# Moving the expert gate from the per-seat result rows to the per-token scatter add in the MoE part of the trunk kernel

A Trainium2 kernel in raw Bass, reviewed for correctness before it was run.

## The reference

~~~python
import math
import jax, jax.numpy as jnp
from jax import lax
import numpy as np
D_MODEL = 1024
BATCH = 1
SEQ = 256
DEPTH = 2
N_HEADS = 8
HEAD_DIM = 64
V_HEAD_DIM = 2 * HEAD_DIM
ATTN_QK_W = N_HEADS * 2 * HEAD_DIM
ATTN_V_W = N_HEADS * V_HEAD_DIM
Q_BLOCK = 128
CONV_W = 1024
CONV_K = 3
NUM_BUCKETS = 32
MAX_DISTANCE = 128
FF_DENSE = 2816
N_EXPERTS = 8
TOP_K = 2
FF_EXPERT = 3584
RMS_EPS = 1e-6
IN_W = 2 * ATTN_QK_W + ATTN_V_W + 3 * CONV_W + 2 * D_MODEL
N_DENSE_LAYERS = (DEPTH + 1) // 2
N_MOE_LAYERS = DEPTH // 2
kernel_name = "hybrid_diffattn_shortconv_moe_trunk"
def lambda_init_fn(layer_idx):
    return 0.8 - 0.6 * math.exp(-0.3 * layer_idx)
def rmsnorm(x, g):
    xf = x.astype(jnp.float32)
    y = xf * lax.rsqrt(jnp.mean(xf * xf, axis=-1, keepdims=True) + RMS_EPS)
    return (y * g.astype(jnp.float32)).astype(x.dtype)
def t5_causal_bucket(dist):
    max_exact = NUM_BUCKETS // 2
    is_small = dist < max_exact
    d = jnp.maximum(dist, 1).astype(jnp.float32)
    large = max_exact + (jnp.log(d / max_exact) / math.log(MAX_DISTANCE / max_exact)
                         * (NUM_BUCKETS - max_exact)).astype(jnp.int32)
    large = jnp.minimum(large, NUM_BUCKETS - 1)
    return jnp.where(is_small, dist, large)
def diff_attention(q, k, v, bias_dist, lam, lam_init, subln_g):
    B, S = q.shape[0], q.shape[1]
    nblk = S // Q_BLOCK
    scale = HEAD_DIM ** -0.5
    qb = q.reshape(B, nblk, Q_BLOCK, N_HEADS, 2, HEAD_DIM).swapaxes(0, 1)
    kf = k.astype(jnp.float32)
    vf = v.astype(jnp.float32)
    kpos = jnp.arange(S, dtype=jnp.int32)
    g = subln_g.astype(jnp.float32) * (1.0 - lam_init)
    def one_block(args):
        blk, qblk = args
        qpos = blk * Q_BLOCK + jnp.arange(Q_BLOCK, dtype=jnp.int32)
        dist = qpos[:, None] - kpos[None, :]
        bias = bias_dist[:, jnp.maximum(dist, 0)]
        s = jnp.einsum('bqhmd,bkhmd->bhmqk', qblk.astype(jnp.float32) * scale, kf)
        s = s + bias[None, :, None]
        s = jnp.where(dist >= 0, s, -jnp.inf)
        p = jax.nn.softmax(s, axis=-1)
        w = p[:, :, 0] - lam * p[:, :, 1]
        o = jnp.einsum('bhqk,bkhe->bqhe', w, vf)
        o = o * lax.rsqrt(jnp.mean(o * o, axis=-1, keepdims=True) + RMS_EPS) * g
        return o
    out = lax.map(one_block, (jnp.arange(nblk, dtype=jnp.int32), qb))
    return out.swapaxes(0, 1).reshape(B, S, ATTN_V_W).astype(q.dtype)
def short_gated_conv(h, gate_b, gate_c, conv_w):
    u = gate_c * h
    up = jnp.pad(u, ((0, 0), (CONV_K - 1, 0), (0, 0)))
    S = h.shape[1]
    y = conv_w[0] * up[:, 0:S] + conv_w[1] * up[:, 1:S + 1] + conv_w[2] * up[:, 2:S + 2]
    return gate_b * y
def swiglu(h, w_gu, w_down):
    gu = h @ w_gu
    g, u = jnp.split(gu, 2, axis=-1)
    return (jax.nn.silu(g) * u) @ w_down
def moe_swiglu(h, router_w, w_gu, w_down):
    B, S, D = h.shape
    xf = h.reshape(B * S, D)
    logits = (xf @ router_w).astype(jnp.float32)
    top_v, top_i = lax.top_k(logits, TOP_K)
    gates = jax.nn.softmax(top_v, axis=-1)
    cw = jnp.sum(jax.nn.one_hot(top_i, N_EXPERTS, dtype=jnp.float32) * gates[..., None], axis=1)
    cw = cw.astype(h.dtype)
    out = jnp.zeros_like(xf)
    for e in range(N_EXPERTS):
        out = out + cw[:, e:e + 1] * swiglu(xf, w_gu[e], w_down[e])
    return out.reshape(B, S, D)
def setup_inputs(seed: int = 0) -> dict:
    key = jax.random.key(seed)
    ks = jax.random.split(key, 17)
    f32 = jnp.float32
    nrm = lambda k, shape, s: (jax.random.normal(k, shape, f32) * s)
    x = jax.random.normal(ks[0], (BATCH, SEQ, D_MODEL), f32)
    rel_bias = nrm(ks[1], (NUM_BUCKETS, N_HEADS), 0.5)
    mix_norm_g = 1.0 + nrm(ks[2], (DEPTH, D_MODEL), 0.02)
    w_in = nrm(ks[3], (DEPTH, D_MODEL, IN_W), D_MODEL ** -0.5)
    lam_qk = nrm(ks[4], (DEPTH, 4, HEAD_DIM), 0.1)
    subln_g = 1.0 + nrm(ks[5], (DEPTH, V_HEAD_DIM), 0.02)
    conv_w = nrm(ks[6], (DEPTH, CONV_K, CONV_W), CONV_K ** -0.5)
    w_o_attn = nrm(ks[7], (DEPTH, ATTN_V_W, D_MODEL), ATTN_V_W ** -0.5)
    w_o_conv = nrm(ks[8], (DEPTH, CONV_W, D_MODEL), CONV_W ** -0.5)
    w_o = nrm(ks[9], (DEPTH, D_MODEL, D_MODEL), D_MODEL ** -0.5)
    ffn_norm_g = 1.0 + nrm(ks[10], (DEPTH, D_MODEL), 0.02)
    dense_w_gate_up = nrm(ks[11], (N_DENSE_LAYERS, D_MODEL, 2 * FF_DENSE), D_MODEL ** -0.5)
    dense_w_down = nrm(ks[12], (N_DENSE_LAYERS, FF_DENSE, D_MODEL), FF_DENSE ** -0.5)
    router_w = nrm(ks[13], (N_MOE_LAYERS, D_MODEL, N_EXPERTS), D_MODEL ** -0.5)
    expert_w_gate_up = nrm(ks[14], (N_MOE_LAYERS, N_EXPERTS, D_MODEL, 2 * FF_EXPERT), D_MODEL ** -0.5)
    expert_w_down = nrm(ks[15], (N_MOE_LAYERS, N_EXPERTS, FF_EXPERT, D_MODEL), FF_EXPERT ** -0.5)
    final_norm_g = 1.0 + nrm(ks[16], (D_MODEL,), 0.02)
    return {"x": x, "rel_bias": rel_bias, "mix_norm_g": mix_norm_g, "w_in": w_in,
            "lam_qk": lam_qk, "subln_g": subln_g, "conv_w": conv_w,
            "w_o_attn": w_o_attn, "w_o_conv": w_o_conv, "w_o": w_o,
            "ffn_norm_g": ffn_norm_g, "dense_w_gate_up": dense_w_gate_up,
            "dense_w_down": dense_w_down, "router_w": router_w,
            "expert_w_gate_up": expert_w_gate_up, "expert_w_down": expert_w_down,
            "final_norm_g": final_norm_g}
def reference(x, rel_bias, mix_norm_g, w_in, lam_qk, subln_g, conv_w, w_o_attn, w_o_conv, w_o,
              ffn_norm_g, dense_w_gate_up, dense_w_down, router_w, expert_w_gate_up,
              expert_w_down, final_norm_g):
    B, S, D = x.shape
    dists = jnp.arange(S, dtype=jnp.int32)
    bias_dist = rel_bias.astype(jnp.float32)[t5_causal_bucket(dists)].T
    offs = np.cumsum([ATTN_QK_W, ATTN_QK_W, ATTN_V_W, CONV_W, CONV_W, CONV_W, D_MODEL]).tolist()
    for l in range(DEPTH):
        h = rmsnorm(x, mix_norm_g[l])
        z = h @ w_in[l]
        q, k, v, ch, cb, cc, ga, gc = jnp.split(z, offs, axis=-1)
        q = q.reshape(B, S, N_HEADS, 2, HEAD_DIM)
        k = k.reshape(B, S, N_HEADS, 2, HEAD_DIM)
        v = v.reshape(B, S, N_HEADS, V_HEAD_DIM)
        lq = lam_qk[l].astype(jnp.float32)
        lam_init = lambda_init_fn(l)
        lam = jnp.exp(jnp.sum(lq[0] * lq[1])) - jnp.exp(jnp.sum(lq[2] * lq[3])) + lam_init
        a = diff_attention(q, k, v, bias_dist, lam, lam_init, subln_g[l])
        c = short_gated_conv(ch, cb, cc, conv_w[l])
        merged = jax.nn.sigmoid(ga) * (a @ w_o_attn[l]) + jax.nn.sigmoid(gc) * (c @ w_o_conv[l])
        x = x + merged @ w_o[l]
        h = rmsnorm(x, ffn_norm_g[l])
        if l % 2 == 0:
            f = swiglu(h, dense_w_gate_up[l // 2], dense_w_down[l // 2])
        else:
            f = moe_swiglu(h, router_w[l // 2], expert_w_gate_up[l // 2], expert_w_down[l // 2])
        x = x + f
    return rmsnorm(x, final_norm_g)
_drawn_inputs = setup_inputs
def setup_inputs(seed=0):
    import zlib
    import numpy as np
    out = dict(_drawn_inputs(seed))
    spreads = {}
    factors = {}
    for name, (base, spread) in spreads.items():
        noise = np.random.default_rng([zlib.crc32(name.encode()), seed]).standard_normal(out[name].shape)
        drawn = base * np.exp(spread * noise) if base else spread * noise
        out[name] = __import__('jax').numpy.asarray(drawn.astype(out[name].dtype))
    for name, factor in factors.items():
        out[name] = (out[name] * factor).astype(out[name].dtype)
    return out
~~~

## The kernel before

This version passed the check below.

Parts that the change does not touch are left out, as marked.

~~~python
import math
from contextlib import ExitStack
import concourse.bass as bass
from concourse import mybir
P = 128
F32 = mybir.dt.float32
F32R = mybir.dt.float32r
I32 = mybir.dt.int32
ALU = mybir.AluOpType
ACT = mybir.ActivationFunctionType
AX = mybir.AxisListType.X
D = 1024
SEQ = 256
TT = SEQ // P
KC = D // P
HEADS = 8
HD = 64
NBUCKETS = 32
EPS = 1e-6
DEPTH = 2
FF = 2816
FE = 3584
EXPERTS = 8
CHUNK = 512
HALF = 2048
RAW = 6
SPLIT = 3
FFW = 256
FSTEPS = FF // FFW
MSTEPS = FE // CHUNK
SLOTS = 4
COLS = EXPERTS + SLOTS
WIDE = EXPERTS // 2
NARROW = P // 2
LINE = 384
COPIES = P // HEADS
BIG = 1e30
MIX_HALVES = 44
DENSE_HALVES = 3 * FSTEPS
BLOCK_HALVES = 6 * MSTEPS
CYCLES = BLOCK_HALVES // RAW
# ... lines 42 to 44 left out
UNIT = [("v", 0), ("q", 0), ("k", 0), ("q", 1), ("k", 1), ("v", 1), ("ch", 0), ("cc", 0), ("cb", 0),
        ("ch", 1), ("cc", 1), ("cb", 1), ("ga", 0), ("ga", 1), ("gc", 0), ("gc", 1),
        ("conv", 0), ("conv", 1), ("attn", 0), ("attn", 1), ("wo", 0), ("wo", 1)]
UNITS = len(UNIT)
W_IN_COL = {"q": 0, "k": D, "v": 2 * D, "ch": 3 * D, "cb": 4 * D, "cc": 5 * D, "ga": 6 * D, "gc": 7 * D}
S_CONV, S_ATTN, S_WO = (2 * UNIT.index((kind, 0)) for kind in ("conv", "attn", "wo"))
# ... lines 51 to 67 left out
JOBS = mixer_jobs()
JOB_BANKS = {"scores": (4, 5), "turn_w": (6,), "values": (7,), "turn_a": (6,),
             "turn_u": (4, 5), "turn_m": (6, 7)}
TURNED_UNITS = ("q", "k", "cb")
# ... lines 72 to 81 left out
BANK_AT, JOB_BEFORE, BANK_USES, LAST_JOB = count_bank_uses()
NORM_AT = {0: 0, 1: MIX_HALVES, 2: MIX0[1], 3: MOE0}
NORM_BANK = {0: 4, 1: 4, 2: 0, 3: 4}
X_ADDS = {1: 4, 2: 8, 3: 12}
def lambda_init(layer):
    return 0.8 - 0.6 * math.exp(-0.3 * layer)
def build(nc, x, rel_bias, mix_norm_g, lam_qk, subln_g, conv_w, ffn_norm_g, router_w, final_norm_g,
          mix_slabs, dense_slabs, expert_slabs, bucket_of, out):
    lines = nc.dram_tensor("bias_lines", (HEADS, P, LINE), F32, kind="Internal").ap()
    with ExitStack() as ctx:
        def sb(name, shape, dt=F32):
            return ctx.enter_context(nc.sbuf_tensor(name, shape, dt))
        def sem(name):
            return ctx.enter_context(nc.semaphore(name))
# ... lines 96 to 98 left out
        X = sb("X", [P, TT, D])
# ... lines 100 to 110 left out
        with ExitStack() as trunk:
            def shared(name, shape, dt=F32):
                return trunk.enter_context(nc.sbuf_tensor(name, shape, dt))
# ... lines 114 to 161 left out
        cap = sb("cap", [P, EXPERTS])
        over = sb("over", [P, EXPERTS])
        count_a = sb("count_a", [P, EXPERTS])
        count_b = sb("count_b", [P, EXPERTS])
        col_of = sb("col_of", [P, 2 * EXPERTS])
        within = sb("within", [P, TT, EXPERTS])
        gates = sb("gates", [P, TT, EXPERTS])
        src = sb("src", [P, 6, 2 * EXPERTS])
        seats = sb("seats", [P, 2 * TT + 1, COLS])
        seat = sb("seat", [P, 2 * TT + 1])
        ctl = sb("ctl", [P, 1 + COLS])
        ctl_i = sb("ctl_i", [P, 1 + COLS], I32)
        gate = sb("gate", [P, 1])
        half_ss = sb("half_ss", [P, 2, 2])
        bank = [ctx.enter_context(nc.psum_tensor(f"bank{b}", [P, CHUNK], F32)) for b in range(8)]
        def k_tok(buf):
            return buf[:, :].rearrange("p (k t) -> p k t", t=SEQ)
        def tok_d(buf):
            return buf[:, :].rearrange("p (t d) -> p t d", t=TT)
        def tok_c(buf):
            return buf[:, :].rearrange("p (t c) -> p t c", t=TT)
        def quad(ap):
            return ap.rearrange("p (c n) -> p c n", n=P)
        rs_row = pairs[:, 0:SEQ]
        beats, ties = pairs[:, :].rearrange("p (a t e j) -> p a t e j", a=2, t=TT, e=EXPERTS)[:, 0], pairs[:, :].rearrange(
# ... lines 187 to 253 left out
        route_ready, moe_init = sem("route_ready"), sem("moe_init")
        e_silu, e_rows, e_turn, e_hi, e_lo = sem("e_silu"), sem("e_rows"), sem("e_turn"), sem("e_hi"), sem("e_lo")
        y_hi_ready, y_lo_ready, scatter_ps, x_add = sem("y_hi_ready"), sem("y_lo_ready"), sem("scatter_ps"), sem("x_add")
        pick_ready = sem("pick_ready")
        def lo_turned(q, t, g):
            return 4 * q + 2 * t + g + 1
        def normed(q):
            return route_rows if q == 3 else hrow
        spread_ps, spread_ready = sem("spread_ps"), sem("spread_ready")
        gather_ps, xg_act, xg_dve, xg_both = sem("gather_ps"), sem("xg_act"), sem("xg_dve"), sem("xg_both")
        f_silu, f_prod = sem("f_silu"), sem("f_prod")
        col_ready, iota_ready, fold_ready = sem("col_ready"), sem("iota_ready"), sem("fold_ready")
        early_raw = {MOE0 + 3: v_buf[:, :], MOE0 + 4: bias_flat[:, 0:HALF]}
        moe_hi = {0: w_hi[:, 0, :], 1: w_hi[:, 1, :], 2: w_hi[:, 2, :], 3: e_k[:, :],
                  4: hT[:, :, KC * P:2 * KC * P], 5: e_q[:, :]}
        moe_lo = {0: w_lo[:, 0, :], 1: w_lo[:, 1, :], 2: w_lo[:, 2, :], 3: e_uy[:, 0:HALF],
                  4: e_v[:, :], 5: e_bias[:, :]}
        def hi_slot(n):
            return moe_hi[n % RAW] if n >= MOE0 else w_hi[:, n % SPLIT, :]
        def lo_slot(n):
            return moe_lo[n % RAW] if n >= MOE0 else w_lo[:, n % SPLIT, :]
        def in_pair(ap):
            return ap.rearrange("p (h c) -> p h c", h=2)
        def raw_of(n, early):
            return early_raw[n] if early else w_raw[:, n % RAW, :]
# ... lines 279 to 302 left out
        def split_hi(act, n, cyc=0):
# ... lines 304 to 309 left out
            if n >= MOE0 and n % RAW == 4:
                act.activation(hi_slot(n), in_pair(raw_of(n, early)),
                               ACT.Copy).then_inc(hi_ready, 1)
            else:
                act.activation(hi_slot(n), raw_of(n, early), ACT.Copy).then_inc(hi_ready, 1)
        def split_lo(eng, n, cyc=0):
            early = is_opening(n, cyc) and n in early_raw
            eng.wait_ge(hi_ready, n + 1 + RAW * cyc)
            if n >= MOE0 and n % RAW == 4:
                eng.tensor_tensor(in_pair(lo_slot(n)), in_pair(raw_of(n, early)), hi_slot(n),
                                  ALU.subtract).then_inc(lo_ready, 1)
            else:
                eng.tensor_tensor(lo_slot(n), raw_of(n, early), hi_slot(n), ALU.subtract).then_inc(lo_ready, 1)
        def product(pe, dst, hi, lo, whi, wlo, first, last):
            pe.matmul(dst, hi, whi, start=first, stop=False, skip_group_check=True)
# ... lines 325 to 453 left out
        def _(pool):
            pool.memset(ident[:, :], 0.0).then_inc(pool_step, 1)
            pool.memset(ones[:, :], 1.0).then_inc(pool_step, 1)
            pool.memset(uT[:, :, :], 0.0).then_inc(pool_step, 1)
# ... lines 458 to 568 left out
        def _(act):
            def bias_lines():
                act.wait_ge(conv_ps, 1)
                act.activation(convT[:, :, :, :].rearrange("p l w c -> p (l w c)"),
                               bank[4][:, LINE:LINE + DEPTH * 3 * KC], ACT.Copy).then_inc(conv_sb, 1)
                act.wait_ge(line_ps, 1)
                act.activation(bias[:, 0, :], bank[5][:, 0:LINE], ACT.Copy).then_inc(line_sb, 1)
                act.wait_ge(line_sb, 1)
                act.dma_start(lines.rearrange("h (r c) j -> (h r) c j", r=COPIES),
# ... lines 578 to 590 left out
            def norm_hi(q, t, g):
                act.wait_ge(norm_ps, 4 * q + 2 * t + g + 1)
                act.activation(k_tok(hT_hi)[:, 4 * g:4 * g + 4, P * t:P * t + P],
                               bank_quads(NORM_BANK[q] + 2 * t + g), ACT.Copy).then_inc(hT_hi_ready, 1)
            def first_split_hi(c):
                cols = slice(CHUNK * c, CHUNK * (c + 1))
                act.wait_ge(landed[0], 16)
                act.activation(hi_slot(0)[:, cols], raw_of(0, False)[:, cols],
                               ACT.Copy).then_inc(hi_ready if c == 3 else first_hi, 1)
            def first_norm():
                norm_hi(0, 0, 0)
# ... lines 602 to 626 left out
            def mixer(layer):
                n0 = MIX0[layer]
                for s in range(MIX_HALVES + 1):
                    if s < MIX_HALVES - 1:
                        split_hi(act, n0 + s + 2)
                    if s == 38 and layer == 1:
                        act.wait_ge(rtr_in, 16)
                        act.activation(rtr_parts[:, :, 0, :], rtr[:, :].rearrange("p (k e) -> p k e", e=EXPERTS),
                                       ACT.Copy).then_inc(rtr_hi_ready, 1)
                    if s == 2 and layer == 0:
                        bias_lines()
# ... lines 638 to 651 left out
                    for u in range(UNITS):
# ... lines 653 to 662 left out
                        if kind == "cb":
                            act.wait_ge(c_ready, 2 * (2 * layer + i) + 2)
                            act.activation(k_tok(cT_hi)[:, 4 * i:4 * i + 4, :], yTv, ACT.Copy).then_inc(cT_hi_ready, 1)
                        if kind == "v":
                            for t in range(TT):
                                act.activation(v_rows[:, t, CHUNK * i:CHUNK * (i + 1)], banks[t][:, :],
                                               ACT.Copy, scale=rs[:, t:t + 1]).then_inc(v_ready, 1)
                        if kind == "ch":
                            for t in range(TT):
                                act.activation(tok_c(part)[:, t], banks[t][:, :], ACT.Copy,
                                               scale=rs[:, t:t + 1]).then_inc(ch_ready, 1)
                        if kind == "ga":
                            if i:
                                rows_turned(act, layer, s)
                            for t in range(TT):
                                act.activation(sig_attn[i][:, t], banks[t][:, :], ACT.Sigmoid,
                                               scale=rs[:, t:t + 1]).then_inc(sig_ready, 1)
                        if kind == "gc":
                            if i == 0:
                                job_in_bank(act, layer, ("scores", HEADS - 1), 5)
                            for t in range(TT):
                                act.activation(sig_conv[:, t, CHUNK * i:CHUNK * (i + 1)], banks[t][:, :],
                                               ACT.Sigmoid, scale=rs[:, t:t + 1]).then_inc(sig_ready, 1)
                    for kind, i in JOBS[s - 1] if s else []:
                        def full(b):
                            job_in_bank(act, layer, (kind, i), b)
                        if kind == "turn_w":
                            full(6)
                            if i or layer:
                                pl, ph = (layer, i - 1) if i else (layer - 1, HEADS - 1)
                                job_in_bank(act, pl, ("values", ph), 7)
                            act.activation(wgtT[:, :], bank[6][:, 0:LINE], ACT.Copy).then_inc(wgtT_ready, 1)
                        if kind == "values":
                            full(7)
# ... lines 697 to 702 left out
                            act.activation(arow[:, :, :].rearrange("p t e -> p (t e)"), bank[7][:, 0:SEQ],
                                           ACT.Copy).then_inc(o_out, 1)
                        if kind == "turn_a":
                            full(6)
                            act.activation(k_tok(aT_hi)[:, i, :], bank[6][:, 0:SEQ], ACT.Copy).then_inc(aT_hi_ready, 1)
                        if kind == "turn_u":
                            if i or layer:
                                act.wait_ge(yT_ready, 4 * (2 * layer + i))
                            for t in range(TT):
                                full(4 + t)
                                act.activation(uT[:, :, 2 + P * t:2 + P * t + P], bank_quads(4 + t),
                                               ACT.Copy).then_inc(uT_ready, 1)
                            if i:
                                act.wait_ge(cT_lo_ready, 2 * layer + i)
                            act.wait_ge(uT_ready, 2 * (2 * layer + i) + 2)
                            for c in range(4):
                                act.activation(yTv[:, c, :], uT[:, c, 2:2 + SEQ], ACT.Copy,
                                               scale=convT[:, layer, 2, 4 * i + c:4 * i + c + 1]).then_inc(tap_ready, 1)
                        if kind == "turn_m":
                            for t in range(TT):
                                full(6 + t)
                                act.activation(k_tok(hT_hi)[:, 4 * i:4 * i + 4, P * t:P * t + P], bank_quads(6 + t),
                                               ACT.Copy).then_inc(mT_hi_ready, 1)
            def dense():
                def silu(m):
                    for t in range(TT):
                        act.wait_ge(d_rows, 2 * m + 1)
                        act.activation(tok_c(part)[:, t, 0:FFW], bank[t][:, 0:FFW], ACT.Silu,
                                       scale=rs[:, t:t + 1]).then_inc(d_silu, 1)
                def turn_hi(m, last=False):
                    act.wait_ge(d_turn, m + 1)
                    act.activation(ffT_hi if not last else last_hi, bank[2][:, :], ACT.Copy).then_inc(d_hi, 1)
                n0 = DENSE0
                split_hi(act, n0 + 2)
# ... lines 737 to 758 left out
            def experts():
# ... lines 760 to 762 left out
                for t in range(TT):
                    act.activation(route_rows[:, t, :], route_rows[:, t, :], ACT.Copy,
                                   scale=rs[:, t:t + 1]).then_inc(rows_scaled, 1)
                act.wait_ge(gap_ready, 1)
                act.activation(gap[:, :], gap[:, :], ACT.Exp).then_inc(gap_exp, 1)
                act.wait_ge(seats_ready, 1)
                act.activation(places[:, :, :].rearrange("p a e -> p (a e)"), bank[5][:, 0:3 * EXPERTS],
                               ACT.Copy).then_inc(places_out, 1)
                split_hi(act, MOE0 + 3)
                def gathered(g, i, two=False):
                    act.wait_ge(gather_ps, 2 * g + i + 1)
                    if two:
                        act.activation(xg_two[:, 4 * i:4 * i + 4, 0:NARROW], bank_quads(6 + i)[:, :, 0:NARROW],
                                       ACT.Copy).then_inc(xg_act, 1)
                    else:
                        act.activation(xg_hi[:, CHUNK * i:CHUNK * (i + 1)], bank[6 + i][:, :],
                                       ACT.Copy).then_inc(xg_act, 1)
                def take_y(b):
                    act.wait_ge(half_used, MOE0 + BLOCK_HALVES * b)
                    act.wait_ge(spread_ready, 2 * b)
                    for hf in range(2):
                        act.activation(y_hi[:, CHUNK * hf:CHUNK * (hf + 1)], bank[4 + hf][:, :], ACT.Copy,
                                       scale=gate[:, 0:1]).then_inc(y_hi_ready, 1)
                def silu(b, m, at):
                    act.wait_ge(half_used, at)
                    act.wait_ge(e_rows, MSTEPS * b + m + 1)
                    act.activation(part[:, 0:CHUNK], bank[0][:, :], ACT.Silu).then_inc(e_silu, 1)
                def turn_hi(b, m, par):
                    act.wait_ge(e_turn, MSTEPS * b + m + 1)
                    act.activation(ff_hi[par], bank[2][:, :], ACT.Copy).then_inc(e_hi, 1)
                def take_gate(b, m, at):
                    act.wait_ge(half_used, at)
                    act.wait_ge(e_rows, MSTEPS * b + m + 1)
                    act.wait_ge(e_turn, MSTEPS * b + m)
                    act.activation(gate_raw, bank[0][:, :], ACT.Copy).then_inc(e_silu, 1)
                def take_up(at):
                    act.wait_ge(half_used, at)
                    act.activation(up_raw, bank[1][:, :], ACT.Copy).then_inc(e_rows, 1)
                def fold_silu(b, m):
                    act.wait_ge(e_turn, MSTEPS * b + m + 1)
                    act.activation(silu_T, bank[2][:, 0:SEQ], ACT.Silu).then_inc(f_silu, 1)
                def fold_hi(i2, m, par):
                    act.wait_ge(f_prod, MSTEPS * i2 + m + 1)
                    act.activation(ff_two[par][:, :, 0:NARROW], prod_T.rearrange("p (j s) -> p j s", s=NARROW),
                                   ACT.Copy).then_inc(e_hi, 1)
                def spread_out(b):
                    act.wait_ge(spread_ps, b + 1)
                    act.activation(spread_r, bank[7][:, 0:SEQ].rearrange("p (t j) -> p t j", t=TT),
                                   ACT.Copy).then_inc(spread_ready, 1)
                    act.activation(gate[:, :], bank[7][:, SEQ:SEQ + 1], ACT.Copy).then_inc(spread_ready, 1)
                def hi(c, *halves):
                    for i in halves:
                        split_hi(act, MOE0 + i, c)
                def wide_block(b, opening=False, next_narrow=False):
                    c = CYCLES * b
                    used = MOE0 + RAW * c
                    if not opening:
                        hi(c, 3)
                        take_y(b)
                        hi(c, 4, 5)
                    silu(b, 0, used + 2)
                    hi(c, 6, 7, 8, 9)
# ... lines 825 to 939 left out
            for hf in range(2):
                for t in range(TT):
                    act.wait_ge(x_add, 4 * blocks + 2 * hf + t + 1)
                    act.activation(part[:, 0:CHUNK], X[:, t, CHUNK * hf:CHUNK * (hf + 1)], ACT.Square,
                                   accum_out=half_ss[:, hf, t:t + 1]).then_inc(ss_ready, 1)
                    act.wait_ge(ss_ready, 8 + 2 * hf + t + 1)
            act.wait_ge(gain_done, 1)
            act.wait_ge(rs_ready, 5)
            act.activation(hrow[:, 0, :], hrow[:, 0, :], ACT.Copy, scale=rs[:, 0:1]).then_inc(out_scaled, 1)
            act.wait_ge(out_scaled, 1)
            act.dma_start(out[0, 0:P, :], hrow[:, 0, :]).then_inc(out_sent, 16)
        @block.vector
        def _(dve):
            count = [0]
            def chain(ins):
                count[0] += 1
                ins.then_inc(dve_step, 1)
                dve.wait_ge(dve_step, count[0])
            def rsqrt_of(sums, scale):
                v, t, y = nw[0][:, :], nw[1][:, :], nwi[:, :].bitcast(F32)
                chain(dve.tensor_scalar(v, sums, scale, EPS, ALU.mult, ALU.add))
# ... lines 961 to 983 left out
            def add_sums(q, t, hf):
# ... lines 985 to 989 left out
                cols = slice(CHUNK * hf, CHUNK * (hf + 1))
                dve.tensor_tensor(X[:, t, cols], X[:, t, cols], bank[b][:, :], ALU.add).then_inc(x_new, 1)
            def norm_lo(q, t, g):
                dve.wait_ge(hT_hi_ready, 4 * q + 2 * t + g + 1)
                dve.tensor_tensor(k_tok(hT_lo)[:, 4 * g:4 * g + 4, P * t:P * t + P],
                                  bank_quads(NORM_BANK[q] + 2 * t + g),
                                  k_tok(hT_hi)[:, 4 * g:4 * g + 4, P * t:P * t + P],
                                  ALU.subtract).then_inc(hT_lo_ready, 1)
            def first_split_lo(c):
                cols = slice(CHUNK * c, CHUNK * (c + 1))
# ... lines 1000 to 1003 left out
                dve.tensor_tensor(lo_slot(0)[:, cols], raw_of(0, False)[:, cols], hi_slot(0)[:, cols],
                                  ALU.subtract).then_inc(lo_ready if c == 3 else first_lo, 1)
            def first_norm():
                raw_rows(0, 0, 0)
# ... lines 1008 to 1037 left out
            def mixer(layer):
                n0 = MIX0[layer]
                for s in range(MIX_HALVES + 1):
# ... lines 1041 to 1058 left out
                    if s == 38 and layer == 1:
                        dve.wait_ge(rtr_hi_ready, 1)
                        dve.tensor_tensor(rtr_parts[:, :, 1, :], rtr[:, :].rearrange("p (k e) -> p k e", e=EXPERTS),
                                          rtr_parts[:, :, 0, :], ALU.subtract).then_inc(rtr_lo_ready, 1)
                    for u in range(UNITS):
                        if last_half(u) != s - 1:
# ... lines 1065 to 1112 left out
                    for u in range(UNITS):
                        kind, i = UNIT[u]
                        if kind == "cb" and last_half(u) == s - 1:
                            dve.wait_ge(cT_hi_ready, 2 * layer + i + 1)
                            dve.tensor_tensor(k_tok(cT_lo)[:, 4 * i:4 * i + 4, :], yTv,
                                              k_tok(cT_hi)[:, 4 * i:4 * i + 4, :],
                                              ALU.subtract).then_inc(cT_lo_ready, 1)
                    for kind, i in jobs:
                        head = HEADS * layer + i
# ... lines 1122 to 1139 left out
                        if kind == "turn_a":
                            dve.wait_ge(aT_hi_ready, head + 1)
                            dve.tensor_tensor(k_tok(aT_lo)[:, i, :], bank[6][:, 0:SEQ], k_tok(aT_hi)[:, i, :],
                                              ALU.subtract).then_inc(aT_lo_ready, 1)
                        if kind == "turn_u":
                            dve.wait_ge(uT_ready, 2 * (2 * layer + i) + 2)
# ... lines 1146 to 1160 left out
                        if kind == "turn_m":
                            for t in range(TT):
                                dve.wait_ge(mT_hi_ready, 2 * (2 * layer + i) + t + 1)
                                dve.tensor_tensor(k_tok(hT_lo)[:, 4 * i:4 * i + 4, P * t:P * t + P], bank_quads(6 + t),
                                                  k_tok(hT_hi)[:, 4 * i:4 * i + 4, P * t:P * t + P],
                                                  ALU.subtract).then_inc(mT_lo_ready, 1)
            def dense():
                def gated(m):
# ... lines 1169 to 1175 left out
                def turn_lo(m, last=False):
                    dve.wait_ge(d_hi, m + 1)
                    hi, lo = (last_hi, last_lo) if last else (ffT_hi, ffT_lo)
                    dve.tensor_tensor(lo, bank[2][:, :], hi, ALU.subtract).then_inc(d_lo, 1)
                n0 = DENSE0
                split_lo(dve, n0 + 2)
# ... lines 1182 to 1200 left out
            def route():
# ... lines 1202 to 1226 left out
                chain(dve.tensor_reduce(top[:, :, :], picked[:, :, :, :], AX, ALU.add))
                dve.tensor_tensor(gap[:, :], top[:, 1, :], top[:, 0, :], ALU.subtract).then_inc(gap_ready, 1)
                dve.wait_ge(place_ps, 1)
                place = bank[5][:, 0:TT * EXPERTS].rearrange("p (t e) -> p t e", t=TT)
# ... lines 1231 to 1241 left out
            def route_gates():
# ... lines 1243 to 1249 left out
                dve.tensor_tensor(gates[:, :, :], picked[:, 0, :, :], picked[:, 1, :, :],
                                  ALU.add).then_inc(gates_ready, 1)
                dve.wait_ge(gates_ready, 1)
                chain(dve.tensor_copy(seats[:, TT:2 * TT, 0:1], gates[:, :, 0:1]))
                chain(dve.memset(seats[:, 2 * TT:2 * TT + 1, 0:1], 0.0))
                dve.tensor_tensor(fold[:, :], ident[:, 0:NARROW], ident[:, NARROW:P], ALU.add).then_inc(fold_ready, 1)
            def experts():
                for sm, n in ((e_rows, 1), (e_lo, 1), (y_hi_ready, 2), (scatter_ps, 4), (x_add, 4)):
                    dve.sem_inc(sm, n)
                dve.sem_inc(moe_init, 1)
                route()
                def make_pick(g, seat_only=False):
                    dve.tensor_copy(seat[:, :], seats[:, :, bass.ds(g, 1)].rearrange("p c o -> p (c o)")).then_inc(col_ready, 1)
                    dve.wait_ge(col_ready, g + 1)
                    dve.scalar_tensor_tensor(out=iota_x[:, :], in0=upper[:, :], scalar=seat[:, 2 * TT:2 * TT + 1],
                                             in1=iota_1[:, :], op0=ALU.mult, op1=ALU.add).then_inc(iota_ready, 1)
                    dve.wait_ge(iota_ready, g + 1)
                    if not seat_only:
                        for t in range(TT):
                            dve.tensor_scalar(pick[:, t, :], iota_x[:, :], seat[:, t:t + 1], None,
                                              ALU.is_equal).then_inc(pick_ready, 1)
                def gathered(g, i, two=False):
                    dve.wait_ge(xg_act, 2 * g + i + 1)
                    if two:
                        dve.tensor_tensor(xg_two[:, 4 * i:4 * i + 4, NARROW:P], bank_quads(6 + i)[:, :, NARROW:P],
                                          xg_two[:, 4 * i:4 * i + 4, 0:NARROW], ALU.subtract).then_inc(xg_dve, 1)
                    else:
                        cols = slice(CHUNK * i, CHUNK * (i + 1))
                        dve.tensor_tensor(xg_lo[:, cols], bank[6 + i][:, :], xg_hi[:, cols],
                                          ALU.subtract).then_inc(xg_dve, 1)
                def take_y(b):
                    for hf in range(2):
                        dve.wait_ge(y_hi_ready, 2 * b + hf + 1)
                        dve.scalar_tensor_tensor(out=y_lo[:, CHUNK * hf:CHUNK * (hf + 1)], in0=bank[4 + hf][:, :],
                                                 scalar=gate[:, 0:1], in1=y_hi[:, CHUNK * hf:CHUNK * (hf + 1)],
                                                 op0=ALU.mult, op1=ALU.subtract).then_inc(y_lo_ready, 1)
                def add_scattered(b, i):
                    t, hf = i // 2, i % 2
                    dve.wait_ge(scatter_ps, 4 * b + i + 1)
                    dve.tensor_tensor(X[:, t, CHUNK * hf:CHUNK * (hf + 1)], X[:, t, CHUNK * hf:CHUNK * (hf + 1)],
                                      bank[(6, 7, 3, 6)[i]][:, :], ALU.add).then_inc(x_add, 1)
                def gated(b, m, at):
                    dve.wait_ge(half_used, at)
                    dve.wait_ge(e_silu, MSTEPS * b + m + 1)
                    dve.wait_ge(e_lo, MSTEPS * b + m + 1)
                    dve.tensor_tensor(rows[:, 0:CHUNK], bank[1][:, :], part[:, 0:CHUNK], ALU.mult).then_inc(e_rows, 1)
                def turn_lo(b, m, par):
                    dve.wait_ge(e_hi, MSTEPS * b + m + 1)
                    dve.tensor_tensor(ff_lo[par], bank[2][:, :], ff_hi[par], ALU.subtract).then_inc(e_lo, 1)
                def fold_prod(b, i2, m):
                    dve.wait_ge(f_silu, MSTEPS * i2 + m + 1)
                    dve.tensor_tensor(prod_T, bank[2][:, SEQ:2 * SEQ], silu_T, ALU.mult).then_inc(f_prod, 1)
                def fold_lo(b, m, par):
                    dve.wait_ge(e_hi, MSTEPS * b + m + 1)
                    dve.tensor_tensor(ff_two[par][:, :, NARROW:P], prod_T.rearrange("p (j s) -> p j s", s=NARROW),
                                      ff_two[par][:, :, 0:NARROW], ALU.subtract).then_inc(e_lo, 1)
                def lo(c, *halves):
                    for i in halves:
# ... lines 1308 to 1415 left out
                    narrow_block(2 * i + 1, i)
                    wide_block(2 * i + 2, next_narrow=True)
                narrow_block(5, 2)
                with dve.Fori(6, last) as b:
                    wide_block(b)
                narrow_block(last, 3, closing=True)
                blocks = last + 1
                take_y(blocks)
                for i in range(4):
                    t, hf = i % 2, i // 2
                    cols = slice(CHUNK * hf, CHUNK * (hf + 1))
                    dve.wait_ge(scatter_ps, 4 * blocks + i + 1)
                    dve.tensor_tensor(X[:, t, cols], X[:, t, cols], bank[i][:, :], ALU.add).then_inc(x_add, 1)
                dve.wait_ge(x_add, 4 * blocks + 4)
            def constants():
                dve.wait_ge(lam_in, 16)
                for i in range(2):
                    chain(dve.tensor_tensor(lamq[:, :, 2 * i, :], lamq[:, :, 2 * i, :], lamq[:, :, 2 * i + 1, :], ALU.mult))
                    chain(dve.tensor_reduce(lam4[:, i, :], lamq[:, :, 2 * i, :], AX, ALU.add))
                dve.sem_inc(lam_sums, 1)
                dve.wait_ge(sub_in, 16)
                for l in range(DEPTH):
                    chain(dve.tensor_scalar(gsub[:, l, :], gsub[:, l, :], 1.0 - lambda_init(l), None, ALU.mult))
                dve.sem_inc(gsub_ready, 1)
            def lambdas():
                dve.wait_ge(lam_exp, 1)
                chain(dve.tensor_tensor(neg_lam[:, :], lam4[:, 1, :], lam4[:, 0, :], ALU.subtract))
                for l in range(DEPTH):
                    chain(dve.tensor_scalar(neg_lam[:, l:l + 1], neg_lam[:, l:l + 1], lambda_init(l), None, ALU.subtract))
# ... lines 1445 to 1467 left out
        def _(pe):
            def bias_lines():
                n = DEPTH * 3 * KC
                pe.wait_ge(conv_in, 16)
                pe.transpose(bank[4][:, LINE:LINE + n], conv_rows[:, :], ident[0:n, 0:n]).then_inc(conv_ps, 1)
                pe.wait_ge(bucket_in, 16)
                pe.wait_ge(relb_ready, 1)
# ... lines 1475 to 1687 left out
            def experts():
# ... lines 1689 to 1776 left out
                def scatter(b, i):
                    t, hf = i // 2, i % 2
                    bk = (6, 7, 3, 6)[i]
                    if i == 3:
                        pe.wait_ge(x_add, 4 * b + 1)
                    cols = slice(CHUNK * hf, CHUNK * (hf + 1))
                    pe.matmul(bank[bk][:, :], spread_r[:, t, :], y_hi[:, cols], start=True, stop=False)
                    pe.matmul(bank[bk][:, :], spread_r[:, t, :], y_lo[:, cols], start=False,
                              stop=True).then_inc(scatter_ps, 1)
                def spread(b, opening):
                    if not opening:
                        pe.wait_ge(x_add, 4 * b + 2)
                    pe.wait_ge(pick_ready, 2 * b + 2)
                    pe.wait_ge(iota_ready, b + 1)
                    for t in range(TT):
                        pe.transpose(bank[7][:, P * t:P * t + P], pick[:, t, :], ident[:, :])
                    for t in range(TT):
                        ins = pe.matmul(bank[7][:, SEQ:SEQ + 1], pick[:, t, :], seat[:, TT + t:TT + t + 1],
                                        start=t == 0, stop=t == TT - 1)
                    ins.then_inc(spread_ps, 1)
                pe.wait_ge(moe_init, 1)
                def block(b, two=False, opening=False, closing=False):
                    c = CYCLES * b
                    turned = fold_turn if two else turn
                    if closing:
                        pe.wait_ge(xg_both, 1)
                    for hf in range(2):
                        pe.wait_ge(xg_act, 2 * b + hf + 1)
                        pe.wait_ge(xg_dve, 2 * b + hf + 1)
                        up_half(MOE0, c, 0, hf, two)
                    up(MOE0 + 2, c, 1, two)
# ... lines 1808 to 1812 left out
                    else:
                        pe.wait_ge(y_lo_ready, 2 * b)
                        for i in range(3):
                            scatter(b, i)
# ... lines 1817 to 1820 left out
                    def step(n, m, cyc, par, first=False):
                        pe.wait_ge(e_silu, MSTEPS * b + m)
                        up(n, cyc, 0, two)
                        turned(b, m - 1)
                        up(n + 2, cyc, 1, two)
                        down(n + 4, cyc, b, m - 2, par, two, first)
                    step(MOE0 + 8, 2, c, 0, first=True)
                    with pe.Fori(0, 2) as it:
                        for j in range(2):
                            step(MOE0 + 14 + 6 * j, 2 * it + 3 + j, c + 2 * it, (j + 1) % 2)
                    turned(b, MSTEPS - 1)
                    if not closing:
                        pe.wait_ge(spread_ready, 2 * b + 2)
                        if not opening:
                            pe.wait_ge(x_add, 4 * b + 4)
                        gather(b + 1)
                    down(MOE0 + BLOCK_HALVES - 4, c, b, MSTEPS - 2, 1, two)
                    down(MOE0 + BLOCK_HALVES - 2, c, b, MSTEPS - 1, 0, two)
                gather(0)
                block(0, opening=True)
                pe.wait_ge(route_ready, 1)
                last = pe.value_load(ctl_i[0:1, 0:1], min_val=EXPERTS - 1, max_val=EXPERTS - 1 + SLOTS)
                pe.wait_ge(fold_ready, 1)
                with pe.Fori(0, 2) as i:
                    block(2 * i + 1, two=True)
                    block(2 * i + 2)
                block(5, two=True)
                with pe.Fori(6, last) as b:
                    block(b)
                block(last, two=True, closing=True)
                blocks = last + 1
                pe.wait_ge(spread_ready, 2 * blocks)
                pe.wait_ge(x_add, 4 * blocks)
                for hf in range(2):
                    pe.wait_ge(y_lo_ready, 2 * blocks + hf - 1)
                    for t in range(TT):
                        cols = slice(CHUNK * hf, CHUNK * (hf + 1))
                        pe.matmul(bank[2 * hf + t][:, :], spread_r[:, t, :], y_hi[:, cols], start=True, stop=False)
                        pe.matmul(bank[2 * hf + t][:, :], spread_r[:, t, :], y_lo[:, cols], start=False,
                                  stop=True).then_inc(scatter_ps, 1)
            pe.wait_ge(zero_ready, 1)
            for _ in range(16):
                pe.matmul(bank[0][:, :], zero_r[:, 0:P], zero_r[:, :], start=True, stop=True)
            pe.wait_ge(const_ready, 4)
# ... lines 1865 to 1878 left out
_INS = ["x", "rel_bias", "mix_norm_g", "lam_qk", "subln_g", "conv_w", "ffn_norm_g", "router_w", "final_norm_g"]
# ... lines 1880 to 1912 left out
def kernel(**inputs):
# ... lines 1914 to 1918 left out
    def feed(name, a):
        arrays[name] = np.ascontiguousarray(a)
        args.append(nc.dram_tensor(name, arrays[name].shape, F32, kind="ExternalInput").ap())
# ... lines 1922 to 1929 left out
    out = nc.dram_tensor("out", (1, SEQ, D), F32, kind="ExternalOutput").ap()
# ... lines 1931 to 1933 left out
~~~

## The change

The gate of an expert block used to be routed to its seats by two extra matmuls, copied out by ScalarE, and multiplied into `y_hi` and `y_lo`. The new version scatters the ungated result and multiplies by the token's own gate in the add to `X`, with one `scalar_tensor_tensor` in place of a `tensor_tensor`. Because `seat` is refilled for the next block before the adds run, `make_pick` first saves the old gates in `gate_kept`. This drops two PE matmuls and one ScalarE copy per block, and takes the gate off the path between the down product and the scatter.

~~~diff
--- before.py
+++ after.py
@@ -170,9 +170,9 @@
         seats = sb("seats", [P, 2 * TT + 1, COLS])
         seat = sb("seat", [P, 2 * TT + 1])
         ctl = sb("ctl", [P, 1 + COLS])
         ctl_i = sb("ctl_i", [P, 1 + COLS], I32)
-        gate = sb("gate", [P, 1])
+        gate_kept = sb("gate_kept", [P, TT])
         half_ss = sb("half_ss", [P, 2, 2])
         bank = [ctx.enter_context(nc.psum_tensor(f"bank{b}", [P, CHUNK], F32)) for b in range(8)]
         def k_tok(buf):
             return buf[:, :].rearrange("p (k t) -> p k t", t=SEQ)
@@ -262,8 +262,9 @@
         spread_ps, spread_ready = sem("spread_ps"), sem("spread_ready")
         gather_ps, xg_act, xg_dve, xg_both = sem("gather_ps"), sem("xg_act"), sem("xg_dve"), sem("xg_both")
         f_silu, f_prod = sem("f_silu"), sem("f_prod")
         col_ready, iota_ready, fold_ready = sem("col_ready"), sem("iota_ready"), sem("fold_ready")
+        gates_kept = sem("gates_kept")
         early_raw = {MOE0 + 3: v_buf[:, :], MOE0 + 4: bias_flat[:, 0:HALF]}
         moe_hi = {0: w_hi[:, 0, :], 1: w_hi[:, 1, :], 2: w_hi[:, 2, :], 3: e_k[:, :],
                   4: hT[:, :, KC * P:2 * KC * P], 5: e_q[:, :]}
         moe_lo = {0: w_lo[:, 0, :], 1: w_lo[:, 1, :], 2: w_lo[:, 2, :], 3: e_uy[:, 0:HALF],
@@ -778,12 +779,11 @@
                         act.activation(xg_hi[:, CHUNK * i:CHUNK * (i + 1)], bank[6 + i][:, :],
                                        ACT.Copy).then_inc(xg_act, 1)
                 def take_y(b):
                     act.wait_ge(half_used, MOE0 + BLOCK_HALVES * b)
-                    act.wait_ge(spread_ready, 2 * b)
                     for hf in range(2):
-                        act.activation(y_hi[:, CHUNK * hf:CHUNK * (hf + 1)], bank[4 + hf][:, :], ACT.Copy,
-                                       scale=gate[:, 0:1]).then_inc(y_hi_ready, 1)
+                        act.activation(y_hi[:, CHUNK * hf:CHUNK * (hf + 1)], bank[4 + hf][:, :],
+                                       ACT.Copy).then_inc(y_hi_ready, 1)
                 def silu(b, m, at):
                     act.wait_ge(half_used, at)
                     act.wait_ge(e_rows, MSTEPS * b + m + 1)
                     act.activation(part[:, 0:CHUNK], bank[0][:, :], ACT.Silu).then_inc(e_silu, 1)
@@ -808,9 +808,8 @@
                 def spread_out(b):
                     act.wait_ge(spread_ps, b + 1)
                     act.activation(spread_r, bank[7][:, 0:SEQ].rearrange("p (t j) -> p t j", t=TT),
                                    ACT.Copy).then_inc(spread_ready, 1)
-                    act.activation(gate[:, :], bank[7][:, SEQ:SEQ + 1], ACT.Copy).then_inc(spread_ready, 1)
                 def hi(c, *halves):
                     for i in halves:
                         split_hi(act, MOE0 + i, c)
                 def wide_block(b, opening=False, next_narrow=False):
@@ -1258,8 +1257,10 @@
                     dve.sem_inc(sm, n)
                 dve.sem_inc(moe_init, 1)
                 route()
                 def make_pick(g, seat_only=False):
+                    if not seat_only:
+                        dve.tensor_copy(gate_kept[:, :], seat[:, TT:2 * TT]).then_inc(gates_kept, 1)
                     dve.tensor_copy(seat[:, :], seats[:, :, bass.ds(g, 1)].rearrange("p c o -> p (c o)")).then_inc(col_ready, 1)
                     dve.wait_ge(col_ready, g + 1)
                     dve.scalar_tensor_tensor(out=iota_x[:, :], in0=upper[:, :], scalar=seat[:, 2 * TT:2 * TT + 1],
                                              in1=iota_1[:, :], op0=ALU.mult, op1=ALU.add).then_inc(iota_ready, 1)
@@ -1279,16 +1280,19 @@
                                           ALU.subtract).then_inc(xg_dve, 1)
                 def take_y(b):
                     for hf in range(2):
                         dve.wait_ge(y_hi_ready, 2 * b + hf + 1)
-                        dve.scalar_tensor_tensor(out=y_lo[:, CHUNK * hf:CHUNK * (hf + 1)], in0=bank[4 + hf][:, :],
-                                                 scalar=gate[:, 0:1], in1=y_hi[:, CHUNK * hf:CHUNK * (hf + 1)],
-                                                 op0=ALU.mult, op1=ALU.subtract).then_inc(y_lo_ready, 1)
+                        dve.tensor_tensor(y_lo[:, CHUNK * hf:CHUNK * (hf + 1)], bank[4 + hf][:, :],
+                                          y_hi[:, CHUNK * hf:CHUNK * (hf + 1)], ALU.subtract).then_inc(y_lo_ready, 1)
                 def add_scattered(b, i):
                     t, hf = i // 2, i % 2
+                    if i == 0:
+                        dve.wait_ge(gates_kept, b)
                     dve.wait_ge(scatter_ps, 4 * b + i + 1)
-                    dve.tensor_tensor(X[:, t, CHUNK * hf:CHUNK * (hf + 1)], X[:, t, CHUNK * hf:CHUNK * (hf + 1)],
-                                      bank[(6, 7, 3, 6)[i]][:, :], ALU.add).then_inc(x_add, 1)
+                    cols = slice(CHUNK * hf, CHUNK * (hf + 1))
+                    dve.scalar_tensor_tensor(out=X[:, t, cols], in0=bank[(6, 7, 3, 6)[i]][:, :],
+                                             scalar=gate_kept[:, t:t + 1], in1=X[:, t, cols],
+                                             op0=ALU.mult, op1=ALU.add).then_inc(x_add, 1)
                 def gated(b, m, at):
                     dve.wait_ge(half_used, at)
                     dve.wait_ge(e_silu, MSTEPS * b + m + 1)
                     dve.wait_ge(e_lo, MSTEPS * b + m + 1)
@@ -1424,9 +1428,10 @@
                 for i in range(4):
                     t, hf = i % 2, i // 2
                     cols = slice(CHUNK * hf, CHUNK * (hf + 1))
                     dve.wait_ge(scatter_ps, 4 * blocks + i + 1)
-                    dve.tensor_tensor(X[:, t, cols], X[:, t, cols], bank[i][:, :], ALU.add).then_inc(x_add, 1)
+                    dve.scalar_tensor_tensor(out=X[:, t, cols], in0=bank[i][:, :], scalar=seat[:, TT + t:TT + t + 1],
+                                             in1=X[:, t, cols], op0=ALU.mult, op1=ALU.add).then_inc(x_add, 1)
                 dve.wait_ge(x_add, 4 * blocks + 4)
             def constants():
                 dve.wait_ge(lam_in, 16)
                 for i in range(2):
@@ -1788,12 +1793,9 @@
                         pe.wait_ge(x_add, 4 * b + 2)
                     pe.wait_ge(pick_ready, 2 * b + 2)
                     pe.wait_ge(iota_ready, b + 1)
                     for t in range(TT):
-                        pe.transpose(bank[7][:, P * t:P * t + P], pick[:, t, :], ident[:, :])
-                    for t in range(TT):
-                        ins = pe.matmul(bank[7][:, SEQ:SEQ + 1], pick[:, t, :], seat[:, TT + t:TT + t + 1],
-                                        start=t == 0, stop=t == TT - 1)
+                        ins = pe.transpose(bank[7][:, P * t:P * t + P], pick[:, t, :], ident[:, :])
                     ins.then_inc(spread_ps, 1)
                 pe.wait_ge(moe_init, 1)
                 def block(b, two=False, opening=False, closing=False):
                     c = CYCLES * b
@@ -1829,9 +1831,9 @@
                         for j in range(2):
                             step(MOE0 + 14 + 6 * j, 2 * it + 3 + j, c + 2 * it, (j + 1) % 2)
                     turned(b, MSTEPS - 1)
                     if not closing:
-                        pe.wait_ge(spread_ready, 2 * b + 2)
+                        pe.wait_ge(spread_ready, b + 1)
                         if not opening:
                             pe.wait_ge(x_add, 4 * b + 4)
                         gather(b + 1)
                     down(MOE0 + BLOCK_HALVES - 4, c, b, MSTEPS - 2, 1, two)
@@ -1848,9 +1850,9 @@
                 with pe.Fori(6, last) as b:
                     block(b)
                 block(last, two=True, closing=True)
                 blocks = last + 1
-                pe.wait_ge(spread_ready, 2 * blocks)
+                pe.wait_ge(spread_ready, blocks)
                 pe.wait_ge(x_add, 4 * blocks)
                 for hf in range(2):
                     pe.wait_ge(y_lo_ready, 2 * blocks + hf - 1)
                     for t in range(TT):
~~~

## The check

The check is the build for the chip, then a run in the instruction-level simulator with its race detector on. The run must end, and the outputs must be finite and agree with the reference within bounds. The ways it can end:

A. it passes
B. a data race: two accesses to the same memory (SBUF, PSUM or DRAM) that nothing orders, a PSUM bank conflict among them
C. a semaphore race: a wait that different increments can meet, or an increment or clear that is not ordered with a wait and can change what the wait sees
D. deadlock or hang: instructions wait on each other for ever, whether the build finds the cycle, the simulator stops, or the run times out
E. NaN or inf turns up in an output or on the way
F. wrong values: finite, but they differ from the reference by more than the check allows
G. a read of memory that was never written or still holds another tile's data, or an access out of bounds
H. the build refuses the kernel: no space, an operand or instruction that the hardware rules do not allow, or a check of the builder such as low-precision accumulation
I. the chip stops the program with an error

## The review, before the run

**Algebra and layout.** The old result for a token was the sum over seats of `spread * gate[seat] * y`, with `gate = pick^T @ seat gates`. A seat belongs to one token, so the gate factors out. In narrow blocks columns j and j+64 pick the same token, and both copies get that token's gate. Tokens outside the block get gate times 0. A non-finite gate would already have spoiled the old matmul. `gate_kept[:, t:t+1]` has the same token partition and tile as `X[:, t, cols]`. The bank maps `(6, 7, 3, 6)[i]` and final `bank[i]` still match the scatter. Safe.

**Which block's gates.** `add_scattered(b, i)` adds block b-1. `make_pick(b)` saves `seat` (column b-1) before loading column b, so after it `gate_kept` is right for block b. Non-seat-only calls for g = 1..b give `gates_kept` = b, which meets `dve.wait_ge(gates_kept, b)` exactly. After `make_pick(last)` nothing refills `seat`, so the final adds correctly read `seat[:, TT + t:TT + t + 1]` for column `last`.

**First call.** A normal `make_pick(0)` would read unwritten `seat`. `col_ready` reaching g+1 allows one call per g, and `pick_ready` 2b+2 needs a pick for every block. The separate fill of column 0 after `route_gates` fits `make_pick(0, seat_only=True)`, which skips the save. The call itself is not shown.

**Overwriting `gate_kept`.** `make_pick(b+1)` must follow `add_scattered(b, 3)` in VectorE order. It rewrites `pick`, which PE's `spread(b)` transposes, so it must come after `spread_ps` b+1. `spread` itself waits `x_add` 4b+2, so adds 0 and 1 are done. Adds 2 and 3 depend on program order in lines not shown. A pick before add 3 would give wrong values. PE needs all four adds (`x_add` 4b+4) before `gather(b+1)`, so adds first is the natural order.

**Same-engine hazards on VectorE.**
- The copy into `gate_kept` reads `seat` written earlier, and `col_ready` was waited.
- The adds wait `gates_kept` before reading. That wait also orders successive saves.
- Two write-after-read pairs have no semaphore: the save reads `seat` and the next instruction writes it, and adds 2 and 3 read `gate_kept` before the next save.
- One in-order engine finishes the earlier reads first. The Trainium skill's VectorE page documents stale same-engine read-after-write, not this direction.
- `fold_lo` reading `prod_T` before the next `fold_prod` looks like the same pattern in the passing version.
- This is the place that deserves the least trust.

**`spread_ready`.** It now rises once per block. PE waits b+1 before `gather(b+1)` overwrites bank 7, and `blocks` = last+1 before the final scatter. `spread_out(0..last)` gives exactly last+1. An unadjusted hidden wait would hang, but both visible PE waits were adjusted.

**Removed ScalarE wait in `take_y`.** It only protected `gate`. Banks 4 and 5, and the old reads of `y_hi`, are covered by `half_used` ≥ MOE0 + BLOCK_HALVES * b, which PE reaches after its earlier scatters.

**Bank 7.** `spread` now issues two transposes into disjoint columns, with the increment on the last. Only columns 0:SEQ are read. The earlier add from bank 7 is covered by `x_add` 4b+2.

**`x_add` and `X`.** Initial 4 plus four per block gives 4b+i+1 after `add_scattered(b, i)`. Counts are unchanged, and the next block's read of `X` is ordered through PE's 4b+4 wait.

**Operands and space.** The old `take_y` already used `scalar_tensor_tensor` with a PSUM `in0`, an SBUF pointer scalar and an SBUF `in1`. The new ops have one PSUM input. `gate_kept` adds four bytes per partition, and there is one more semaphore. A bare loop variable as wait value is a small build risk.

**Numerics.** The hi/lo split of the ungated `y` has the same relative error, and the gate is applied in fp32.

Chances: A 74%, B 10%, C 1%, D 4%, E 1%, F 5%, G 2%, H 2%, I 1%.
Forecast: A

## The result

The version failed with a data race.

~~~text
RaceCondition: Single-core race (core 0)
WRITE(seat) without proper synchronization with prior op READ(seat) which is DVE instruction #620, but this WRITE is only synchronized with DVE instructions through #614.
Prior Instruction I-5261 : DVE TensorCopy wait:S[spread_ps]>=1 out=[dt.float32@gate_kept_set:[[2, 128], [1, 2]]] in=[dt.float32@seat_set+2:[[5, 128], [1, 2]]]  update:S[gates_kept]++1
Current Instruction I-5262 : DVE TensorCopy out=[dt.float32@seat_set:[[5, 128], [1, 5]]] in=[dt.float32@seats_set+1:[[60, 128], [12, 5]]]  update:S[col_ready]++1
~~~

## The repair

A later version passed the same check. Against the failing version:

~~~diff
--- before.py
+++ after.py
@@ -1253,19 +1253,21 @@
                 chain(dve.memset(seats[:, 2 * TT:2 * TT + 1, 0:1], 0.0))
                 dve.tensor_tensor(fold[:, :], ident[:, 0:NARROW], ident[:, NARROW:P], ALU.add).then_inc(fold_ready, 1)
             def experts():
                 for sm, n in ((e_rows, 1), (e_lo, 1), (y_hi_ready, 2), (scatter_ps, 4), (x_add, 4)):
                     dve.sem_inc(sm, n)
                 dve.sem_inc(moe_init, 1)
                 route()
                 def make_pick(g, seat_only=False):
                     if not seat_only:
+                        dve.wait_ge(x_add, 4 * g)
                         dve.tensor_copy(gate_kept[:, :], seat[:, TT:2 * TT]).then_inc(gates_kept, 1)
+                        dve.wait_ge(gates_kept, g)
                     dve.tensor_copy(seat[:, :], seats[:, :, bass.ds(g, 1)].rearrange("p c o -> p (c o)")).then_inc(col_ready, 1)
                     dve.wait_ge(col_ready, g + 1)
                     dve.scalar_tensor_tensor(out=iota_x[:, :], in0=upper[:, :], scalar=seat[:, 2 * TT:2 * TT + 1],
                                              in1=iota_1[:, :], op0=ALU.mult, op1=ALU.add).then_inc(iota_ready, 1)
                     dve.wait_ge(iota_ready, g + 1)
                     if not seat_only:
                         for t in range(TT):
                             dve.tensor_scalar(pick[:, t, :], iota_x[:, :], seat[:, t:t + 1], None,
                                               ALU.is_equal).then_inc(pick_ready, 1)
~~~

## Why

**The fault.** The change put a read of `seat` directly before the instruction that refills it. In `make_pick`:

`dve.tensor_copy(gate_kept[:, :], seat[:, TT:2 * TT]).then_inc(gates_kept, 1)`

is followed by

`dve.tensor_copy(seat[:, :], seats[:, :, bass.ds(g, 1)]...).then_inc(col_ready, 1)`.

The first reads columns 2 and 3 of `seat`, since TT is 2. The second overwrites all five columns. Both run on VectorE. The read raises `gates_kept`, but nothing waits on it before the write. The only wait on `gates_kept` is in `add_scattered`, which is another place.

**The message.** The prior instruction is the save: it reads `seat_set+2`, two elements, and updates `gates_kept`. The current instruction is the refill, which reads `seats_set+1`. That offset is column 1, so `g` is 1: the first call that is not `seat_only`. The write is reported as ordered after VectorE instructions through #614 only, while the read is #620. Program order on VectorE alone did not count as ordering for this checker; a completed semaphore wait was needed.

**Why the old code passed.** There, the VectorE reads of `seat` by `is_equal` raised `pick_ready`. PE waited with `pe.wait_ge(pick_ready, 2 * b + 2)` and then raised `spread_ps`. The message shows the save carrying `wait:S[spread_ps]>=1`. That wait covers the earlier picks. It cannot cover the save, which is issued behind it. So the new read falls after the last point at which VectorE learned that its reads of `seat` were complete.

**The repair.** `dve.wait_ge(gates_kept, g)` between the two copies removes the reported race. Calls for g = 1, 2, … each add one, so the count reaches g exactly when the save of that call has completed. The refill then cannot start earlier. This is a real ordering, not a silenced check.

`dve.wait_ge(x_add, 4 * g)` does not touch the reported pair. It guards the next write-after-read pair: the save writes `gate_kept`, which the adds `add_scattered(g - 1, i)` read as their scalar. `x_add` starts at 4 and gains four per block from block 1 on, so 4g means that all adds through `add_scattered(g - 1, 3)` are complete. Before the repair, PE's `pe.wait_ge(x_add, 4 * b + 2)` ahead of `spread_ps` covered adds 0 and 1. On the printed lines, adds 2 and 3 had no such cover. The repaired run ended, so on VectorE those adds must stand before the next `make_pick`; otherwise the engine would wait for its own later increments.

**Not settled.** The failing run reported one race. Whether the `gate_kept` pair would have been reported next is not run, and no run shown tries either line of the repair alone. With the `gates_kept` wait in `make_pick`, the `gates_kept` wait in `add_scattered` looks redundant; removing it is not run.

The repair left the moved gate, the halved `spread_ready` counts and the fewer matmuls of the failing version as they were.

## On a chip

Nothing shown demonstrates harm on a chip. The Trainium skill's page on VectorE perf modes reports stale data for a same-engine read after a write without a semaphore, and its tensor engine page calls VectorE's queue strict FIFO, but a write after a read, as here, is not measured. The missing wait is certain; a wrong gate from it is unproven.

## The review in hindsight

The review found the exact pair, "the save reads `seat` and the next instruction writes it", saw that it had no semaphore, and named it the place that deserves the least trust. It then chose A and gave B only 10%.

The step that went wrong was: "One in-order engine finishes the earlier reads first." That argues about hardware, while the check includes a race detector. Whether that detector takes program order on VectorE as ordering was assumed.

The support offered, "`fold_lo` reading `prod_T` before the next `fold_prod` looks like the same pattern in the passing version", was not closed by a printed line. Two instructions in a row and two instructions separated by waits through ScalarE and PE are different cases.

The printed code held clues. `chain` waits on VectorE's own `dve_step` after each instruction. For `seat` itself, the old `is_equal` reads were carried by `pick_ready` to PE and back by `spread_ps`, though VectorE's wait on `spread_ps` is in a line left out and shows only in the message. Asking which semaphore carries the new read to the refill gives none: `gates_kept` is waited on only in `add_scattered`.

The rest held up: the later version kept the algebra, the block-to-gate matching, the `spread_ready` counts and the `x_add` counts, and it passed. The second pair it listed, adds 2 and 3 against the next save, is the one that the repair's `x_add` wait guards.

## What to carry to other kernels

In hand-synchronised code, a VectorE read added just before VectorE refills the buffer needs a wait that covers its completion, or an explicit drain, before the refill: this race detector did not count program order alone there. For each new read, name the semaphore that carries its completion to the next write; a wait that stands before the read on the same engine cannot cover it. Adding `.then_inc` is only half of the order, so check that a wait stands between the two accesses. A save-then-overwrite change makes two such pairs: the old buffer against its refill, and the saved copy against its next save.
